# A change to a kernel

A Trainium2 kernel in raw Bass for eight cores. Each change is traced through the code before it is run; then its result is given, and at the end why.

## The inputs

From the reference program:

~~~python
D_MODEL = 1024
BATCH = 1
SEQ = 512
DEPTH = 1
HEAD_DIM = 64
ROPE_THETA = 10000.0
EPS = 1e-6
SWA_Q_HEADS = 8
SWA_KV_HEADS = 2
SWA_WINDOW = 128
SWA_BLOCK = 128
MOBA_HEADS = 8
MOBA_BLOCK = 256
MOBA_TOPK = 3
MOBA_Q_CHUNK = 16
GLA_HEADS = 4
GLA_DK = 64
GLA_DV = 128
GLA_GATE_RANK = 16
GLA_TAU = 16.0
GLA_CHUNK = 64
N_BRANCH = 3
SWA_WIDTH = SWA_Q_HEADS * HEAD_DIM
MOBA_WIDTH = MOBA_HEADS * HEAD_DIM
GLA_WIDTH = GLA_HEADS * GLA_DV
D_FF = -(-8 * D_MODEL // (3 * 256)) * 256
IN_SIZES = (
    SWA_Q_HEADS * HEAD_DIM, SWA_KV_HEADS * HEAD_DIM, SWA_KV_HEADS * HEAD_DIM,
    MOBA_HEADS * HEAD_DIM, MOBA_HEADS * HEAD_DIM, MOBA_HEADS * HEAD_DIM,
    GLA_HEADS * GLA_DK, GLA_HEADS * GLA_DK, GLA_HEADS * GLA_DV,
    GLA_GATE_RANK, GLA_HEADS * GLA_DV,
    N_BRANCH * D_MODEL,
)
D_IN = sum(IN_SIZES)
kernel_name = "hybrid_swa_moba_gla_block"
_drawn_inputs = setup_inputs
def setup_inputs(seed: int = 0) -> dict:
    key = jax.random.key(seed)
    ks = jax.random.split(key, 24)
    f32 = jnp.float32
    nrm = lambda k, shape, scale: jax.random.normal(k, shape, f32) * scale
    gain = lambda k, shape: 1.0 + 0.05 * jax.random.normal(k, shape, f32)
    return {
        "x": nrm(ks[0], (BATCH, SEQ, D_MODEL), 1.0),
        "positions": jnp.broadcast_to(jnp.arange(SEQ, dtype=jnp.int32), (BATCH, SEQ)),
        "attn_norm": gain(ks[1], (DEPTH, D_MODEL)),
        "w_in": nrm(ks[2], (DEPTH, D_MODEL, D_IN), D_MODEL ** -0.5),
        "swa_q_norm": gain(ks[3], (DEPTH, HEAD_DIM)),
        "swa_k_norm": gain(ks[4], (DEPTH, HEAD_DIM)),
        "swa_sinks": nrm(ks[5], (DEPTH, SWA_Q_HEADS), 0.5),
        "moba_q_norm": gain(ks[6], (DEPTH, HEAD_DIM)),
        "moba_k_norm": gain(ks[7], (DEPTH, HEAD_DIM)),
        "gla_w_alpha": nrm(ks[8], (DEPTH, GLA_GATE_RANK, GLA_HEADS * GLA_DK), GLA_GATE_RANK ** -0.5),
        "gla_b_alpha": nrm(ks[9], (DEPTH, GLA_HEADS * GLA_DK), 0.1),
        "gla_out_norm": gain(ks[10], (DEPTH, GLA_DV)),
        "w_branch_swa": nrm(ks[11], (DEPTH, SWA_WIDTH, D_MODEL), SWA_WIDTH ** -0.5),
        "w_branch_moba": nrm(ks[12], (DEPTH, MOBA_WIDTH, D_MODEL), MOBA_WIDTH ** -0.5),
        "w_branch_gla": nrm(ks[13], (DEPTH, GLA_WIDTH, D_MODEL), GLA_WIDTH ** -0.5),
        "w_out": nrm(ks[14], (DEPTH, D_MODEL, D_MODEL), D_MODEL ** -0.5),
        "ffn_norm": gain(ks[15], (DEPTH, D_MODEL)),
        "w_ffn_gate": nrm(ks[16], (DEPTH, D_MODEL, D_FF), D_MODEL ** -0.5),
        "w_ffn_up": nrm(ks[17], (DEPTH, D_MODEL, D_FF), D_MODEL ** -0.5),
        "w_ffn_down": nrm(ks[18], (DEPTH, D_FF, D_MODEL), D_FF ** -0.5),
    }
def setup_inputs(seed=0):
    import zlib
    import numpy as np
    out = dict(_drawn_inputs(seed))
    spreads = {}
    factors = {'swa_q_norm': 8.0,
     'swa_k_norm': 8.0,
     'swa_sinks': 200.0,
     'moba_q_norm': 8.0,
     'moba_k_norm': 8.0,
     'gla_b_alpha': 3.664,
     'gla_out_norm': 2.91}
    for name, (base, spread) in spreads.items():
        noise = np.random.default_rng([zlib.crc32(name.encode()), seed]).standard_normal(out[name].shape)
        drawn = base * np.exp(spread * noise) if base else spread * noise
        out[name] = __import__('jax').numpy.asarray(drawn.astype(out[name].dtype))
    for name, factor in factors.items():
        out[name] = (out[name] * factor).astype(out[name].dtype)
    return out
~~~

## The kernel

This version passes the check below. Parts that the changes do not touch are left out, as marked.

~~~python
from contextlib import ExitStack
import numpy as np
import concourse.bass as bass
from concourse import mybir
F32 = mybir.dt.float32
F32R = mybir.dt.float32r
BF16 = mybir.dt.bfloat16
I32 = mybir.dt.int32
ALU = mybir.AluOpType
ACT = mybir.ActivationFunctionType
AX_X = mybir.AxisListType.X
NCORES = 8
P = 128
D = 1024
S = 512
OWN = S // NCORES
T = S // P
K = D // P
HD = 64
HEADS = 8
KV = 2
PAIRS = HEADS // 2
GH, GDK, GDV = 4, 64, 128
GK = GH * GDK
RANK = 16
F = 2816
FH = F // 2
FK = F // P
WIN = 2 * P
EPS = 1e-6
NEG = -1e30
PAST = S - OWN
C_QA, C_KA, C_VA, C_QB, C_KB, C_VB = 0, 512, 640, 768, 1280, 1792
C_QG, C_KG, C_VG, C_LOW, C_R, C_GATE = 2304, 2560, 2816, 3328, 3344, 3856
KGA_W = GK + RANK
PANELS = [("kga", K, KGA_W, 4, 2), ("kb", K, 512, 4, 2), ("q", K, 1024, 0, 2), ("gate0", K, 1024, 0, 2),
# ... lines 37 to 40 left out
FW = [512, 512, FH - 1024]
# ... lines 42 to 44 left out
CHUNK = 8192
SLOTS = 11
MORE_SLOTS = [("rope", ("gate1", 2)), ("keys_T", ("gate1", 4)), ("linear_values", ("gate2", 4)), ("decays", ("gate2", 4)),
              ("first_rests", ("vb", 0)), ("first_rows", ("vb", 0)), ("last_rests", ("vb", K - 1)),
              ("last_rows", ("vb", K - 1)), ("probabilities", ("br2", 2))]
MORE_SLOT = {}
ALL_SLOTS = SLOTS
# ... lines 52 to 54 left out
CHUNKS = []
AT = {}
STEP = {}
DONE = {}
CHUNK_STEP = []
# ... lines 60 to 76 left out
STREAM = _off
KV_STEPS = [(name, k, w) for name, kt, w, blocks, _ in PANELS if blocks for k in range(kt)]
KV_AT = {(name, k): n for n, (name, k, w) in enumerate(KV_STEPS)}
HI_RING = 4
PLACE = []
AT_ONCE = -1
# ... lines 83 to 90 left out
    _s, _dep = _free.pop(0)
    _uses[_s] += 1
    PLACE.append((_s, _uses[_s], _dep))
XT_AFTER = {0: (1, 2), 1: (3, 4), 2: (5, 6), 3: (7,)}
WARM_UP = 8
COLS = [slice(0, 256), slice(256, 512)]
HALVES_ORDER = [0, 1, 4, 5, 2, 3, 6, 7]
SS_Q = T * HEADS
Q_FG, Q_GQ, Q_GKB, Q_GKA, Q_SINK, Q_GLAG, NQ = 0, 8, 72, 136, 200, 204, 205
def build_layer(nc, x_T, x_own, pos, attn_gain, small_in, w_alpha, key_bias, weights, out):
    ctx = ExitStack()
    with ctx:
        def sem(name):
            return ctx.enter_context(nc.semaphore(name))
        R_RING = 16512
        R_H = R_RING + SLOTS * CHUNK
        R_WHI = R_H + 2 * K * S * 4
        R_ROPE = R_WHI + HI_RING * 2048
        R_LA = R_ROPE + 8192
        R_KB = R_LA + 8192
        R_VG = R_KB + T * 512 * 4
        R_REST = R_VG + T * 512 * 4
        assert K * S * 2 == CHUNK
        def at(name, shape, dt, offset):
            return nc.alloc_sbuf_tensor_at(name, shape, dt, offset=offset)
        R_VB = R_REST
        R_KGA = R_VB + T * 512 * 4
        R_KT = R_KGA + T * GK * 4
# ... lines 119 to 133 left out
        ropa = at("ropa", [P, 2, HEADS, HD], F32, R_ROPE)
        ropb = at("ropb", [P, 2, HEADS, HD], F32, R_ROPE + 4096)
        kmask = at("kmask", [P, S], F32, R_LA)
        la = at("la", [P, T + 2, GK], F32, R_LA)
        sp = at("sp", [P, T, GK], F32, R_LA + 4096)
        ex = at("ex", [P, T, GK], F32, R_LA + 4096)
        ang = at("ang", [P, 3, T + 1, HD // 2], F32, R_LA + 4096)
        turns = at("turns", [P, T + 1, HD // 2], F32, R_LA + 4096 + 1920)
        invf = at("invf", [P, HD // 2], F32, R_LA + 4096 + 2560)
        xT = at("xT", [P, K, S], F32, R_KB)
        kb = at("kb", [P, T, HEADS, HD], F32, R_KB)
        vg = at("vg", [P, T, 512], F32, R_VG)
        off = [R_REST]
        def small(name, shape, dt=F32):
            n = 1
            for v in shape[1:]:
                n *= v
            t = at(name, shape, dt, off[0])
            off[0] += -(-n * (2 if dt == BF16 else 4) // 32) * 32
            return t
# ... lines 154 to 170 left out
        R_KAT = off[0]
        kaT = small("kaT", [P, WIN])
        yaT = at("yaT", [P, PAIRS, OWN], F32, R_KAT)
        R_QT = off[0]
# ... lines 175 to 178 left out
        hO = small("hO", [P, K, OWN])
# ... lines 180 to 184 left out
        R_LOW = off[0]
        alT = small("alT", [P, P])
        low = small("low", [P, T, 32])
        wal = small("wal", [P, GK])
        sr = at("sr", [P, 2 * GDV], F32, R_LOW)
        ycT = at("ycT", [P, GH, OWN], F32, R_LOW + 1024)
        R_CTK = off[0]
        ctk = small("ctk", [P, T, HD])
        stk = small("stk", [P, T, HD])
        tg2 = at("tg2", [P, 512], F32, R_CTK)
        cta = small("cta", [P, 2, HD])
        sta = small("sta", [P, 2, HD])
        ctq = small("ctq", [P, HD])
        stq = small("stq", [P, HD])
        gcol = small("gcol", [P, K])
        posi = small("posi", [P, T + 1], I32)
        posf = small("posf", [P, T + 1])
        sm = small("sm", [P, NQ])
        mask_m = small("mask_m", [P, S], BF16)
        mask_w = small("mask_w", [P, WIN], BF16)
        ident = small("ident", [P, P])
# ... lines 206 to 208 left out
        ones = small("ones", [P, P])
# ... lines 210 to 218 left out
        rr = small("rr", [P, 9])
# ... lines 220 to 225 left out
        qn = qf[:, :].rearrange("p (h d) -> p h d", d=HD)
        PS = ctx.enter_context(nc.psum_tensor("PS", [P, 8, 512], F32))
        w_landed = [sem(f"w_landed{s}") for s in range(ALL_SLOTS)]
        xT_landed = [sem(f"xT_landed{n}") for n in range(K)]
        gain_landed, pos_landed, small_landed = sem("gain_landed"), sem("pos_landed"), sem("small_landed")
        r_ready, r2_ready = sem("r_ready"), sem("r2_ready")
        bias_landed, own_landed = sem("bias_landed"), sem("own_landed")
        out_landed = [sem(f"out_landed{n}") for n in range(2)]
        pe_steps = sem("pe_steps")
        hi_done, lo_done = sem("hi_done"), sem("lo_done")
        act_seq, dve_seq, pool_seq = sem("act_seq"), sem("dve_seq"), sem("pool_seq")
        consts, freqs, ones_set = sem("consts"), sem("freqs"), sem("ones_set")
# ... lines 238 to 265 left out
        BANK = {"q": 0, "gate0": 1, "gate1": 0, "rqg": 4, "gate2": 0, "br0": 4, "br2": 3, "br1": 7, "out": 3,
                "fg0": 4, "fu0": 5, "fg1": 6, "fu1": 7, "fg2": 0, "fu2": 1, "down": 4}
        KV_BANK = {"kga": (0, 1, 2, 3), "kb": (4, 5, 6, 7), "kva": (0, 0), "vg": (6, 7, 1, 5), "vb": (6, 7, 1, 5)}
        PM_BANK = (6, 7, 1, 5)
        PMT_BANK = (3, 0, 2, 4)
        PW_BANK = (2, 3)
        T_BANK = (2, 0)
        BANK2 = {"br1": 5, "out": 6}
        def rows_of(i, h):
            half = h if i < 2 else 1 - h
            return slice(half * OWN, (half + 1) * OWN)
        def slot_of(name, k, c0, c1):
            chunk, first = AT[name, k]
            return ring[PLACE[chunk][0]][:, first + c0:first + c1]
        def lo_of(name, k, w):
            chunk, first = AT[name, k]
            return ring_lo[PLACE[chunk][0]][:, first:first + w]
        def landed(engine, name, k):
            chunk, first = AT[name, k]
            if first == 0:
                s, use, _ = PLACE[chunk]
                engine.wait_ge(w_landed[s], 16 * use)
        @block.sync
        def _(sp_):
            def load_xT(k):
                sp_.dma_start(xT[:, k, :], x_T[k, :, :]).then_inc(xT_landed[k], 16)
            load_xT(0)
            for i, (first, cols) in enumerate(CHUNKS):
                s, use, dep = PLACE[i]
                if dep != AT_ONCE:
                    sp_.wait_ge(pe_steps, CHUNK_STEP[dep])
                if dep == AT["vb", 0][0] and PLACE[i - 1][2] != dep:
                    sp_.dma_start(x_ab[:, :], x_own).then_inc(own_landed, 16)
                src = bass.AP(weights.tensor, first, [[cols, P], [1, cols]])
                sp_.dma_start(ring[s][:, 0:cols], src).then_inc(w_landed[s], 16)
                for k in XT_AFTER.get(i, ()):
                    load_xT(k)
                if i == 5:
                    sp_.dma_start(sm[:, :], small_in).then_inc(small_landed, 16)
                    sp_.dma_start(wal[:, :], w_alpha).then_inc(small_landed, 16)
            for n, c in enumerate(COLS):
                sp_.wait_ge(y_final, n + 1)
                sp_.dma_start(out[:, c], x_ab[:, c]).then_inc(out_landed[n], 16)
            for n in range(2):
                sp_.wait_ge(out_landed[n], 16)
        @block.gpsimd
        def _(pool):
            G = nc.gpsimd
            seq = [0]
            def link(ins):
                seq[0] += 1
                ins.then_inc(pool_seq, 1)
                pool.wait_ge(pool_seq, seq[0])
            def keep(tile, op, base, step, mult, fill):
                n = tile.shape[1]
                return G.affine_select(out=tile, in_=tile, compare_op=op, fill=fill, base=base,
                                       pattern=[[step, n]], channel_multiplier=mult)
            link(G.memset(ident[:, :], 0.0))
            keep(ident[:, :], ALU.not_equal, 0, -1, 1, 1.0).then_inc(consts, 1)
            after, own, past = raw_m[:, 0, :], raw_m[:, 1, :], raw_m[:, 3, :]
            G.memset(raw_m[:, 0:3, :], 1.0)
            G.memset(ctri[:, :], 1.0)
            G.memset(past, 0.0)
            G.memset(am[:, :, :], 0.0)
            link(G.memset(fold[:, :], 0.0))
            keep(after, ALU.is_gt, 0, -1, 1, 0.0)
            keep(own[:, 0:OWN], ALU.is_gt, 0, -1, 1, 0.0)
            keep(own[:, OWN:P], ALU.is_ge, OWN, 1, -1, 0.0)
            for d in (0, OWN, -OWN):
                link(keep(fold[:, :], ALU.not_equal, d, -1, 1, 1.0))
            link(G.memset(past[0:OWN, :], 1.0))
            link(G.memset(own[OWN:P, 0:OWN], 0.0))
            link(G.memset(own[0:OWN, OWN:P], 0.0))
            for h in range(2):
                link(keep(ctri[h * OWN:(h + 1) * OWN, :], ALU.is_ge, 0, 1, -1, 0.0))
            link(G.tensor_copy(identb[:, :], ident[:, :]))
            for n, m in enumerate((after_m, own_m, ones_r, past_m)):
                G.tensor_copy(m[:, :], raw_m[:, n, :])
            G.tensor_copy(cmask[:, :], ctri[:, :]).then_inc(consts, 1)
            pool.wait_ge(consts, 2)
            pool.wait_ge(bias_landed, 16)
            for h in range(2):
                rows = slice(h * OWN, (h + 1) * OWN)
                link(keep(kmask[rows, PAST:S], ALU.is_ge, 0, -1, 1, NEG))
            link(G.tensor_copy(mask_m[:, :], kmask[:, :]))
            for h in range(2):
                rows = slice(h * OWN, (h + 1) * OWN)
                link(keep(kmask[rows, S - WIN:S], ALU.is_gt, S - WIN - PAST + P, 1, -1, NEG))
            G.tensor_copy(mask_w[:, :], kmask[:, S - WIN:S]).then_inc(consts, 1)
        @block.scalar
        def _(act):
            A = nc.scalar.activation
            seq = [0]
            def link(ins):
                seq[0] += 1
                ins.then_inc(act_seq, 1)
                act.wait_ge(act_seq, seq[0])
            act.dma_start(gcol[:, :], attn_gain).then_inc(gain_landed, 16)
            act.dma_start(posi[:, :], pos).then_inc(pos_landed, 16)
            act.dma_start(kmask[:, :], key_bias.to_broadcast([P, S])).then_inc(bias_landed, 16)
            def round_hi(ns):
                for n in ns:
                    name, k, w = KV_STEPS[n]
                    landed(act, name, k)
                    if n >= HI_RING:
                        act.wait_ge(pe_steps, STEP[KV_STEPS[n - HI_RING][:2]])
                    A(whi[n % HI_RING][:, 0:w], slot_of(name, k, 0, w), ACT.Copy).then_inc(hi_done, 1)
            def steps(name):
                return range(KV_AT[name, 0], KV_AT[name, 0] + K)
            act.wait_ge(gain_landed, 16)
            for k in range(K):
                act.wait_ge(xT_landed[k], 16)
                A(hT_h[:, k, :], xT[:, k, :], ACT.Copy, scale=gcol[:, k:k + 1]).then_inc(hT_hi, 1)
                round_hi(steps("kga")[k:k + 1])
            for k in range(K):
                if k % 2 == 0:
                    round_hi(steps("kb")[k // 2:k // 2 + 1])
                sq = sq_a[:, k, :] if k < K // 2 else sq_b[:, k - K // 2, :]
                A(sq, xT[:, k, :], ACT.Square).then_inc(x_squared, 1)
            act.wait_ge(ang_ready, 1)
            A(ang[:, 0:2, :, :], ang[:, 0:2, :, :], ACT.Sin).then_inc(sin_done, 1)
# ... lines 387 to 389 left out
            for t in range(T):
                act.wait_ge(pe_steps, DONE["kb", t])
                A(kb[:, t, :, :], PS[:, KV_BANK["kb"][t], :].rearrange("p (h d) -> p h d", d=HD), ACT.Copy,
                  scale=rr[:, t:t + 1])
                A(kb_sq[:, t, :], PS[:, KV_BANK["kb"][t], :], ACT.Square, scale=rr[:, t:t + 1]).then_inc(kb_out, 1)
            round_hi(steps("kva")[:4])
            act.wait_ge(pe_steps, DONE["q", 0])
            A(qf[:, :], PS[:, 0, :], ACT.Copy, scale=rr[:, 4:5]).then_inc(q_out, 1)
            act.wait_ge(z_read, 1)
            last = A(sp[:, :, :], PS[:, 4:8, 0:GK], ACT.Abs)
            link(last)
            link(A(sp[:, :, :], sp[:, :, :], ACT.Exp, scale=-1.0))
            A(sp[:, :, :], sp[:, :, :], ACT.Ln, bias=1.0).then_inc(soft_done, 1)
            round_hi(steps("kva")[4:])
            act.wait_ge(la_ready, 1)
            A(la_h[:, :, :], la[:, :, :], ACT.Copy).then_inc(la_rounded, 1)
            def gate(b):
                act.wait_ge(pe_steps, DONE[f"gate{b}", 0])
                A(tg[b], PS[:, BANK[f"gate{b}"], :], ACT.Tanh, scale=rr[:, 5:6]).then_inc(gate_out, 1)
            gate(0)
            act.wait_ge(pe_steps, DONE["kva", 1])
            for t in range(2):
                A(kva[:, t, :], PS[:, 0, t * 2 * P:(t + 1) * 2 * P], ACT.Copy,
                  scale=rr[:, T - 2 + t:T - 1 + t]).then_inc(kva_out, 1)
            round_hi(steps("vg")[:4])
            act.wait_ge(pe_steps, DONE["rqg", 0])
            A(sr[:, :], PS[:, 4, 0:2 * GDV], ACT.Tanh, scale=rr[:, 5:6]).then_inc(r_tanh, 1)
            act.wait_ge(sums_done, 1)
            A(qex[0:OWN, :], PS[0:OWN, 5, 0:2 * GDK], ACT.Exp, scale=1 / 16).then_inc(qdecay_out, 1)
# ... lines 419 to 421 left out
            A(ex[0:OWN, 3, :], PS[0:OWN, 3, GK:2 * GK], ACT.Exp, scale=1 / 16)
            A(ex[OWN:P, 3, :], PS[OWN:P, 3, GK:2 * GK], ACT.Exp, scale=-1 / 16).then_inc(decay_done, 1)
            round_hi(steps("vg")[4:])
            for i in range(PAIRS):
                act.wait_ge(kT_T, i + 1)
                A(kT[:, i, :], PS[:, 2 + i % 2, :], ACT.Copy).then_inc(kT_out, 1)
            act.wait_ge(qT_T, 1)
            A(qT[:, :, :], PS[:, 0, :].rearrange("p (i n) -> p i n", i=PAIRS), ACT.Copy).then_inc(qT_out, 1)
            for t in range(T):
                act.wait_ge(pe_steps, DONE["vg", t])
                A(vg[:, t, :], PS[:, KV_BANK["vg"][t], :], ACT.Copy, scale=rr[:, t:t + 1]).then_inc(vg_out, 1)
            act.wait_ge(kdec_ready, 1)
            act.wait_ge(vg_out, T)
            A(vgo[:, :, :], vg[OWN:P, T - 1, :].rearrange("p (i e v) -> p i e v", e=2, v=GDV)[:, :, 0, :],
              ACT.Copy).then_inc(vgo_out, 1)
            round_hi(steps("vb")[:4])
            for n, i in enumerate((0, 2, 1, 3)):
# ... lines 439 to 466 left out
            for i in (0, 2):
                act.wait_ge(pm_T, i + 1)
                A(pmT[:, i, :, :], PS[:, PMT_BANK[i], :].rearrange("p (t n) -> p t n", t=T), ACT.Copy).then_inc(pm_out, 1)
            for t in range(T):
                act.wait_ge(pe_steps, DONE["vb", t])
                A(vb[:, t, :, :], PS[:, KV_BANK["vb"][t], :].rearrange("p (h d) -> p h d", d=HD), ACT.Copy,
                  scale=rr[:, t:t + 1]).then_inc(vb_out, 1)
            for n in range(2):
                act.wait_ge(m_T, n + 1)
                rows = PS[:, T_BANK[n], 0:4 * OWN].rearrange("p (k h n) -> p k h n", h=2, n=OWN)
                for half in range(2):
                    k = 4 * half + 2 * n
                    A(mT[:, k:k + 2, :], rows[:, :, half, :], ACT.Copy, scale=0.5).then_inc(m_out, 1)
            act.wait_ge(x2_ready, 2)
            A(th[:, :], x_ab[:, :], ACT.Square, accum_out=ss[:, 0:1]).then_inc(x2_sq, 1)
            act.wait_ge(r2_ready, 1)
            for g in range(3):
                act.wait_ge(pe_steps, DONE[f"fg{g}", 0])
                if g:
                    act.wait_ge(f_half, g)
                A(th[:, 0:FW[g]], PS[:, BANK[f"fg{g}"], 0:FW[g]], ACT.Tanh, scale=rr[:, 7:8]).then_inc(f_tanh, 1)
        @block.vector
        def _(dve):
            V = nc.vector
            seq = [0]
            def link(ins):
                seq[0] += 1
                ins.then_inc(dve_seq, 1)
                dve.wait_ge(dve_seq, seq[0])
            FACTOR = 64 / 9
            def mean_square(rows, a, n, scale):
                link(V.tensor_scalar(rv[rows, a:n], ss[rows, a:n], FACTOR * scale, FACTOR * EPS, ALU.mult, ALU.add))
            def rsqrt(rows, a, n):
                v, y, u = rv[rows, a:n], ry[rows, a:n], ru[rows, a:n]
                link(V.tensor_scalar(y.bitcast(I32), v.bitcast(I32), 1, None, ALU.logical_shift_right))
                link(V.tensor_scalar(y.bitcast(I32), y.bitcast(I32), -1.0, float(0x5F3759DF), ALU.mult, ALU.add))
                link(V.tensor_tensor(u, y, y, ALU.mult))
                link(V.scalar_tensor_tensor(u, u, -0.5, v, ALU.mult, ALU.mult))
                link(V.scalar_tensor_tensor(y, u, 1.5, y, ALU.add, ALU.mult))
                link(V.tensor_tensor(u, y, y, ALU.mult))
                link(V.tensor_tensor(u, u, v, ALU.mult))
                link(V.scalar_tensor_tensor(u, u, -10 / 3, u, ALU.add, ALU.mult))
                link(V.scalar_tensor_tensor(y, u, 5.0, y, ALU.add, ALU.mult))
            every = slice(0, P)
            half = HD // 2
            V.memset(ones[:, :], 1.0).then_inc(ones_set, 1)
            V.memset(low[:, :, :], 1.0)
            for n in range(half):
                last = V.memset(invf[:, n:n + 1], float(np.float32(10000.0) ** np.float32(-2.0 * n / HD)))
            last.then_inc(freqs, 1)
            def split_lo(ns):
                for n in ns:
                    name, k, w = KV_STEPS[n]
                    dve.wait_ge(hi_done, n + 1)
                    V.tensor_tensor(lo_of(name, k, w), slot_of(name, k, 0, w), whi[n % HI_RING][:, 0:w].bitcast(F32),
                                    ALU.subtract).then_inc(lo_done, 1)
            def steps(name):
                return range(KV_AT[name, 0], KV_AT[name, 0] + K)
            def angles():
                dve.wait_ge(pos_landed, 16)
                dve.wait_ge(freqs, 1)
                link(V.tensor_copy(posf[:, :], posi[:, :]))
                a0 = ang[:, 2, :, :]
                full = [P, T + 1, half]
                link(V.tensor_tensor(a0, posf[:, :].unsqueeze(2).to_broadcast(full),
                                     invf[:, :].unsqueeze(1).to_broadcast(full), ALU.mult))
                magic = 1.5 * 2.0 ** 23
                two_pi = 2.0 * np.pi
                c1 = 6.28125
                c2 = float(np.float32(np.round((two_pi - c1) * 2 ** 22) / 2 ** 22))
                c3 = float(np.float32(two_pi - c1 - c2))
                for n, (turn, shift) in enumerate(((0.25, np.pi / 2), (0.0, 0.0))):
                    r, q = ang[:, n, :, :], turns[:, :, :]
                    link(V.tensor_scalar(q, a0, 1.0 / two_pi, turn, ALU.mult, ALU.add))
                    link(V.tensor_scalar(q, q, magic, None, ALU.add))
                    link(V.tensor_scalar(q, q, magic, None, ALU.subtract))
                    link(V.scalar_tensor_tensor(r, q, -c1, a0, ALU.mult, ALU.add))
                    link(V.scalar_tensor_tensor(r, q, -c2, r, ALU.mult, ALU.add))
                    link(V.scalar_tensor_tensor(r, q, -c3, r, ALU.mult, ALU.add))
                    link(V.tensor_scalar(r, r, float(shift), 3.1415925, ALU.add, ALU.min))
                    last = V.tensor_scalar(r, r, -3.1415925, None, ALU.max)
                    last.then_inc(ang_ready, 1) if n else link(last)
                    split_lo(steps("kb")[2 + n:3 + n])
            def tables():
                dve.wait_ge(small_landed, 32)
                dve.wait_ge(sin_done, 1)
                link(V.tensor_scalar(sm[:, Q_GQ:Q_GQ + HD], sm[:, Q_GQ:Q_GQ + HD], HD ** -0.5, None, ALU.mult))
                V.tensor_scalar(nsink[:, :], sm[:, Q_SINK:Q_SINK + PAIRS], -1.0, None, ALU.mult)
                V.tensor_scalar(sm[:, Q_GLAG:Q_GLAG + 1], sm[:, Q_GLAG:Q_GLAG + 1], 0.5, None, ALU.mult)
                for ct, st_, g, rows in ((ctk[:, :, :], stk[:, :, :], Q_GKB, slice(0, T)),
                                         (cta[:, :, :], sta[:, :, :], Q_GKA, slice(T - 2, T)),
                                         (ctq[:, :].unsqueeze(1), stq[:, :].unsqueeze(1), Q_GQ, slice(T, T + 1))):
                    n = rows.stop - rows.start
                    for h0 in (0, half):
                        gain = sm[:, g + h0:g + h0 + half].unsqueeze(1).to_broadcast([P, n, half])
                        V.tensor_tensor(ct[:, :, h0:h0 + half], ang[:, 0, rows, :], gain, ALU.mult)
                        last = V.tensor_tensor(st_[:, :, h0:h0 + half], ang[:, 1, rows, :], gain, ALU.mult)
                    link(last)
                    last = V.tensor_scalar(st_[:, :, half:HD], st_[:, :, half:HD], -1.0, None, ALU.mult)
                    last.then_inc(tables_done, 1) if g == Q_GQ else link(last)
                dve.wait_ge(tables_done, 1)
            def rope(xs, a, b, ct, st_, n, heads, done, at_=0):
                full = [P, n, heads, HD]
                rs = ry[:, at_:at_ + n * heads].rearrange("p (t h) -> p t h", t=n).unsqueeze(3).to_broadcast(full)
                link(V.tensor_tensor(xs, xs, rs, ALU.mult))
                V.tensor_tensor(a, xs, ct.unsqueeze(2).to_broadcast(full), ALU.mult)
                link(V.tensor_tensor(b, xs, st_.unsqueeze(2).to_broadcast(full), ALU.mult))
                V.tensor_tensor(xs[:, :, :, 0:half], a[:, :, :, 0:half], b[:, :, :, half:HD], ALU.add)
                V.tensor_tensor(xs[:, :, :, half:HD], a[:, :, :, half:HD], b[:, :, :, 0:half],
                                ALU.add).then_inc(done, 1)
            dve.wait_ge(gain_landed, 16)
            for k in range(K):
                dve.wait_ge(hT_hi, k + 1)
                V.scalar_tensor_tensor(hT_l[:, k, :], xT[:, k, :], gcol[:, k:k + 1], hT_h[:, k, :].bitcast(F32),
                                       ALU.mult, ALU.subtract).then_inc(hT_lo, 1)
                split_lo(steps("kga")[k:k + 1])
            V.tensor_tensor(hO[:, :, :], xT[:, :, PAST:S], gcol[:, :].unsqueeze(2).to_broadcast([P, K, OWN]),
                            ALU.mult).then_inc(hO_ready, 1)
            split_lo(steps("kb")[0:2])
            angles()
# ... lines 587 to 596 left out
            V.tensor_scalar(rr[:, 5:6], ry[:, T:T + 1], 0.5, None, ALU.mult)
            V.tensor_scalar(rr[:, 6:7], ry[:, T:T + 1], GDK ** -0.5, None, ALU.mult).then_inc(r_ready, 1)
            dve.wait_ge(r_ready, 1)
            for t in range(T):
                dve.wait_ge(pe_steps, DONE["kga", t])
                V.tensor_scalar(kga[:, t, :], PS[:, t, 0:GK], rr[:, t:t + 1], None, ALU.mult).then_inc(kga_out, 1)
            V.tensor_tensor(low[:, :, 32 - RANK:], PS[:, 0:T, GK:KGA_W],
                            rr[:, 0:T].unsqueeze(2).to_broadcast([P, T, RANK]), ALU.mult).then_inc(kga_out, 1)
            tables()
            dve.wait_ge(low_T, 1)
# ... lines 607 to 612 left out
            dve.wait_ge(z_done, 1)
            V.tensor_scalar(la[:, 0:T, :], PS[:, 4:8, 0:GK], 0.0, None, ALU.min).then_inc(z_read, 1)
            dve.wait_ge(q_out, 1)
            link(V.tensor_tensor(ropa[:, 0, :, :], qn, qn, ALU.mult))
# ... lines 617 to 628 left out
            def rope_keys(n):
                t0 = 2 * n
                rope(kb[:, t0:t0 + 2, :, :], ropa[:, :, :, :], ropb[:, :, :, :], ctk[:, t0:t0 + 2, :],
                     stk[:, t0:t0 + 2, :], 2, HEADS, kb_roped, HEADS * t0)
                dve.wait_ge(kb_roped, n + 1)
# ... lines 634 to 708 left out
            def half_whole(name, n):
                if n == 0:
                    dve.wait_ge(half_done[name], 1)
                    return PS[:, BANK[name], 0:256]
                dve.wait_ge(pe_steps, DONE[name, 0])
                return PS[:, BANK2[name], 0:256]
# ... lines 715 to 753 left out
        def _(pe):
# ... lines 755 to 763 left out
                    def product(j, part):
                        rows = slice(blocks[j] * P, (blocks[j] + 1) * P)
                        c0 = j * w if shared else 0
                        weights_ = lo_of(name, k, w) if part == 2 else whi[n % HI_RING][:, 0:w]
                        return mm(PS[:, KV_BANK[name][j], c0:c0 + w], (hT_l if part == 1 else hT_h)[:, k, rows], weights_,
                                  start=k == 0 and part == 0 and not (shared and j), stop=k == K - 1 and part == 2,
                                  skip_group_check=shared)
                    def wait_for(part):
                        if part == 0:
                            pe.wait_ge(hi_done, n + 1)
                            if rows_hi:
                                pe.wait_ge(rows_hi, k + 1)
                        if part == 1 and rows_lo:
                            pe.wait_ge(rows_lo, k + 1)
                        if part == 2:
                            pe.wait_ge(lo_done, n + 1)
# ... lines 780 to 797 left out
            def pair_panel(name, rowsT, free=None, kt=K, ready=None, ks=None):
                w = next(p[2] for p in PANELS if p[0] == name)
                a = w // 2
                for k in ks or range(kt):
                    landed(pe, name, k)
                    if k == 0 and free:
                        free()
                    if ready:
                        ready(k)
                    lhs = rowsT[:, k, :]
                    mm(PS[0:OWN, BANK[name], 0:a], lhs, slot_of(name, k, 0, a), start=k == 0, stop=k == kt - 1)
                    mm(PS[OWN:P, BANK[name], 0:a], lhs, slot_of(name, k, a, w), start=k == 0,
                       stop=k == kt - 1).then_inc(pe_steps, 1)
            def half_panel(name, rowsT, n, ks, kt=K, ready=None):
                for k in ks:
# ... lines 813 to 821 left out
                    elif k == kt - 1:
                        last.then_inc(half_done[name], 1)
            pe.wait_ge(ones_set, 1)
            for _ in range(WARM_UP):
                mm(PS[:, 7, 0:P], ones[:, :], ones[:, :], start=True, stop=True)
            kv_panel("kga", range(T), rows_hi=hT_hi, rows_lo=hT_lo)
            def sums_of_squares(k):
                if k != 5:
                    return
                pe.wait_ge(sq_added, 1)
                for t in range(T):
                    mm(PS[:, 0, KGA_W + t:KGA_W + t + 1], sq_a[:, 0, t * P:(t + 1) * P], ones[:, 0:1], start=True,
                       stop=True)
                for h in range(2):
                    last = mm(PS[h * OWN:(h + 1) * OWN, 0, KGA_W + T:KGA_W + T + 1], sq_a[:, 0, PAST:S], ones[:, 0:1],
                              start=True, stop=True)
                last.then_inc(x_sums, 1)
# ... lines 839 to 842 left out
            pe.wait_ge(hO_ready, 1)
            pair_panel("q", hO)
            pe.wait_ge(low_out, 1)
            pe.wait_ge(small_landed, 32)
            pe.wait_ge(kb_out, T)
            for t in range(T):
                r = slice(32 * t, 32 * t + 32)
# ... lines 850 to 852 left out
            kv_panel("kva", (T - 2, T - 1), lambda j: pe.wait_ge(q_out, 1))
            pair_panel("rqg", hO, free=lambda: pe.wait_ge(soft_done, 1))
            pe.wait_ge(la_split, 1)
            for t, terms in enumerate([[(after_m, 0), (ones_r, T + 1)], [(after_m, 1), (ones_r, T)],
# ... lines 857 to 863 left out
            def keys_T(pairs):
                pe.wait_ge(kb_roped, 2)
                for i in pairs:
                    if i < 2:
                        pe.wait_ge(decay_done, 1)
                    else:
                        pe.wait_ge(kT_out, i - 1)
                    for t in range(T):
                        last = tr(PS[:, 2 + i % 2, t * P:(t + 1) * P], kb[:, t, 2 * i:2 * i + 2, :]
                                  .rearrange("p h d -> p (h d)"), ident[:, :])
                    last.then_inc(kT_T, 1)
            def queries_T():
                pe.wait_ge(q_roped, 1)
                pe.wait_ge(kva_out, 2)
                for i in range(PAIRS):
                    last = tr(PS[:, 0, i * P:(i + 1) * P], qf[:, i * P:(i + 1) * P], ident[:, :])
                last.then_inc(qT_T, 1)
            def beside_linear_values(k):
                if k == 4:
                    keys_T((0, 1))
                if k == 5:
                    keys_T((2, 3))
                if k == 6:
                    queries_T()
            def linear_values_free(j):
                if j == 2:
                    pe.wait_ge(gate_out, 1)
                if j == 3:
                    pe.wait_ge(qdecay_out, 1)
            kv_panel("vg", range(T), linear_values_free, beside_linear_values)
            pair_panel("gate1", hO, free=lambda: pe.wait_ge(qT_out, 1), ks=range(0, 2))
            pe.wait_ge(r_read, 1)
            pe.wait_ge(ka_roped, 1)
# ... lines 897 to 918 left out
            def window(i):
                return PS[:, PW_BANK[i // 2], (i % 2) * WIN:(i % 2 + 1) * WIN]
# ... lines 921 to 973 left out
            def probabilities_T(i):
                pe.wait_ge(m_probs, i + 1)
                for t in range(T):
                    last = tr(PS[:, PMT_BANK[i], t * P:(t + 1) * P], pm[:, i, t * P:(t + 1) * P], ident[:, :])
                last.then_inc(pm_T, 1)
# ... lines 979 to 1009 left out
            def rows_T(src, bank, n, c0=0, first=0):
                for j in range(first, n):
                    last = tr(PS[:, bank, j * P:(j + 1) * P], src[:, c0 + j * P:c0 + (j + 1) * P], ident[:, :])
                return last
            def merged_T(n):
                pe.wait_ge(merged, n + 1)
                rows_T(mrg, T_BANK[n], 2, 256 * n).then_inc(m_T, 1)
            def second_T(n):
                pe.wait_ge(x2_ready, n + 1)
                rows_T(x_ab, T_BANK[n], 2, 256 * n).then_inc(h2_T, 1)
# ... lines 1020 to 1035 left out
            def hidden_T(g):
                pe.wait_ge(f_ready, g + 1)
                if g == 2:
                    pe.wait_ge(f_out, 1)
                rows_T(act_f, 2 + g % 2, FW[g] // P, 512 * g).then_inc(f_T, 1)
            def second_ready(k):
                if k == 0:
                    pe.wait_ge(h2_out, 2)
                if k == 1:
                    second_T(1)
                if k == 4:
                    pe.wait_ge(h2_out, 4)
            pair_panel("fg0", hO_halves, ready=second_ready)
            pe.wait_ge(x2_sq, 1)
            mm(PS[:, 1, 0:1], fold[:, :], ss[:, 0:1], start=True, stop=True).then_inc(x2_sum, 1)
            pair_panel("fu0", hO_halves)
            pair_panel("fg1", hO_halves)
# ... lines 1053 to 1057 left out
            def hidden_ready(k):
                if k == 0:
                    pe.wait_ge(f_out, 1)
                if k == 8:
                    hidden_T(2)
                    pe.wait_ge(f_out, 2)
                if k == 16:
                    pe.wait_ge(f_out, 3)
            pair_panel("down", OrderedRows(aT, DOWN_ORDER), kt=FK, ready=hidden_ready)
class OrderedRows:
    def __init__(self, tile, order):
        self.tile, self.order = tile, order
    def __getitem__(self, key):
        return self.tile[key[0], self.order[key[1]], key[2]]
DOWN_ORDER = [h * 11 + j for g in (range(0, 4), range(4, 8), range(8, 11)) for h in range(2) for j in g]
def head_order(w):
    return w.reshape(-1, 2, PAIRS, HD).transpose(0, 2, 1, 3).reshape(-1, HEADS * HD)
# ... lines 1075 to 1103 left out
def build_program():
    nc = bass.Bass("TRN2", target_bir_lowering=False)
    def arg(name, shape, dt=F32, kind="ExternalInput"):
        return nc.dram_tensor(name, shape, dt, kind=kind).ap()
    build_layer(nc, arg("in_x_T", [K, P, S]), arg("in_x_own", [P, 512]),
                arg("in_pos", [P, T + 1], I32), arg("in_attn_gain", [P, K]), arg("in_small", [P, NQ]),
                arg("in_w_alpha", [P, GK]),
                arg("in_key_bias", [1, S]), arg("in_weights", [STREAM]), arg("out", [P, 512], kind="ExternalOutput"))
    return nc
def kernel(x, positions, attn_norm, w_in, swa_q_norm, swa_k_norm, swa_sinks, moba_q_norm, moba_k_norm,
           gla_w_alpha, gla_b_alpha, gla_out_norm, w_branch_swa, w_branch_moba, w_branch_gla, w_out,
           ffn_norm, w_ffn_gate, w_ffn_up, w_ffn_down):
    from concourse.bass_utils import run_bass_kernel_spmd
    a = lambda v: np.ascontiguousarray(np.asarray(v))
    rows = lambda v, n: np.repeat(a(v).reshape(1, -1), n, 0)
    x, positions = a(x)[0], a(positions)[0]
    weights = stream(a(w_in)[0], [a(w_branch_swa)[0], a(w_branch_moba)[0], a(w_branch_gla)[0]], a(w_out)[0],
                     a(w_ffn_gate)[0], a(w_ffn_up)[0], a(w_ffn_down)[0])
    halves = lambda v: np.repeat(a(v).reshape(2, -1), OWN, 0)
    sinks = halves(swa_sinks)
    sinks[:, 2:] = sinks[::-1, 2:]
    packed = np.concatenate([
        a(ffn_norm).reshape(K, P).T, np.concatenate([rows(swa_q_norm, OWN), rows(moba_q_norm, OWN)], 0),
        rows(moba_k_norm, P), rows(swa_k_norm, P), sinks, a(gla_out_norm).reshape(P, 1)], 1)
    w_alpha = np.zeros((T, 32, GK), np.float32)
    w_alpha[:, 0] = a(gla_b_alpha)[0]
    w_alpha[:, 32 - RANK:] = a(gla_w_alpha)[0]
    w_alpha = w_alpha.reshape(P, GK)
    x_padded = np.concatenate([np.zeros((PAST, D), x.dtype), x], 0)
    pos_padded = np.concatenate([np.zeros((PAST,), positions.dtype), positions], 0)
    maps = []
    for c in range(NCORES):
        own = slice(c * OWN, (c + 1) * OWN)
        seen = slice(c * OWN, c * OWN + S)
        pos = np.concatenate([pos_padded[seen].reshape(T, P), np.tile(positions[own], 2).reshape(1, P)], 0)
        bias = np.zeros((1, S), np.float32)
        bias[0, 0:PAST - c * OWN] = NEG
        maps.append({
            "in_x_T": a(x_padded[seen].T.reshape(K, P, S)),
            "in_x_own": a(x[own].reshape(OWN, 2, 512).transpose(1, 0, 2).reshape(P, 512)),
            "in_pos": a(pos.T), "in_attn_gain": a(a(attn_norm).reshape(K, P).T), "in_small": packed,
            "in_w_alpha": w_alpha, "in_key_bias": bias, "in_weights": weights})
    res = run_bass_kernel_spmd(build_program(), maps, core_ids=list(range(NCORES)))
    out = np.empty((1, S, D), np.float32)
    for c in range(NCORES):
        out[0, c * OWN:(c + 1) * OWN] = res.results[c]["out"].reshape(2, OWN, 512).transpose(1, 0, 2).reshape(OWN, D)
    return out
~~~

## The check

Each version is built for the chip and then run in the instruction-level simulator with its race detector on. The run must end, and the outputs must be finite and agree with the reference within bounds. A version can fail by a data race, a semaphore race, a deadlock, NaN or inf, wrong values, a read of memory that it has not written, or a refusal by the build. The simulator fills memory that was never written with NaN and refuses most reads of bytes that still belong to an earlier tile.

## Change 1, to the kernel above

~~~diff
--- before.py
+++ after.py
@@ -91,13 +91,15 @@
     _s, _dep = _free.pop(0)
     _uses[_s] += 1
     PLACE.append((_s, _uses[_s], _dep))
-XT_AFTER = {0: (1, 2), 1: (3, 4), 2: (5, 6), 3: (7,)}
-WARM_UP = 8
+HEAD = 16
+X_PIECES = [(0, 1), (1, 3), (3, 5), (5, 8)]
+X_PIECE = {k: n for n, (a, b) in enumerate(X_PIECES) for k in range(a, b)}
+WARM_UP = 10
 COLS = [slice(0, 256), slice(256, 512)]
 HALVES_ORDER = [0, 1, 4, 5, 2, 3, 6, 7]
 SS_Q = T * HEADS
-Q_FG, Q_GQ, Q_GKB, Q_GKA, Q_SINK, Q_GLAG, NQ = 0, 8, 72, 136, 200, 204, 205
-def build_layer(nc, x_T, x_own, pos, attn_gain, small_in, w_alpha, key_bias, weights, out):
+Q_FG, Q_GQ, Q_GKB, Q_GKA, Q_SINK, Q_GLAG, NS = 0, 8, 72, 136, 200, 204, 208
+def build_layer(nc, x_head, x_T, x_own, small_in, weights, out):
     ctx = ExitStack()
     with ctx:
         def sem(name):
@@ -134,6 +136,7 @@
         ropa = at("ropa", [P, 2, HEADS, HD], F32, R_ROPE)
         ropb = at("ropb", [P, 2, HEADS, HD], F32, R_ROPE + 4096)
         kmask = at("kmask", [P, S], F32, R_LA)
+        column = at("column", [P, S], F32, R_LA + 2048)
         la = at("la", [P, T + 2, GK], F32, R_LA)
         sp = at("sp", [P, T, GK], F32, R_LA + 4096)
         ex = at("ex", [P, T, GK], F32, R_LA + 4096)
@@ -141,6 +144,10 @@
         turns = at("turns", [P, T + 1, HD // 2], F32, R_LA + 4096 + 1920)
         invf = at("invf", [P, HD // 2], F32, R_LA + 4096 + 2560)
         xT = at("xT", [P, K, S], F32, R_KB)
+        head = at("head", [P, HEAD + S], F32, R_KB - HEAD * 4)
+        gcol = at("gcol", [P, K], F32, R_KB - HEAD * 4)
+        posi = at("posi", [P, T + 1], I32, R_KB - HEAD * 4 + 4 * K)
+        unseen = at("unseen", [P, 1], F32, R_KB - HEAD * 4 + 4 * (K + T + 1))
         kb = at("kb", [P, T, HEADS, HD], F32, R_KB)
         vg = at("vg", [P, T, 512], F32, R_VG)
         off = [R_REST]
@@ -185,7 +192,6 @@
         R_LOW = off[0]
         alT = small("alT", [P, P])
         low = small("low", [P, T, 32])
-        wal = small("wal", [P, GK])
         sr = at("sr", [P, 2 * GDV], F32, R_LOW)
         ycT = at("ycT", [P, GH, OWN], F32, R_LOW + 1024)
         R_CTK = off[0]
@@ -196,10 +202,10 @@
         sta = small("sta", [P, 2, HD])
         ctq = small("ctq", [P, HD])
         stq = small("stq", [P, HD])
-        gcol = small("gcol", [P, K])
-        posi = small("posi", [P, T + 1], I32)
         posf = small("posf", [P, T + 1])
-        sm = small("sm", [P, NQ])
+        smalls = at("smalls", [P, NS + GK], F32, off[0])
+        sm = small("sm", [P, NS])
+        wal = small("wal", [P, GK])
         mask_m = small("mask_m", [P, S], BF16)
         mask_w = small("mask_w", [P, WIN], BF16)
         ident = small("ident", [P, P])
@@ -226,10 +232,10 @@
         qn = qf[:, :].rearrange("p (h d) -> p h d", d=HD)
         PS = ctx.enter_context(nc.psum_tensor("PS", [P, 8, 512], F32))
         w_landed = [sem(f"w_landed{s}") for s in range(ALL_SLOTS)]
-        xT_landed = [sem(f"xT_landed{n}") for n in range(K)]
-        gain_landed, pos_landed, small_landed = sem("gain_landed"), sem("pos_landed"), sem("small_landed")
+        xT_landed = [sem(f"xT_landed{n}") for n in range(len(X_PIECES))]
+        small_landed = sem("small_landed")
         r_ready, r2_ready = sem("r_ready"), sem("r2_ready")
-        bias_landed, own_landed = sem("bias_landed"), sem("own_landed")
+        own_landed = sem("own_landed")
         out_landed = [sem(f"out_landed{n}") for n in range(2)]
         pe_steps = sem("pe_steps")
         hi_done, lo_done = sem("hi_done"), sem("lo_done")
@@ -287,8 +293,13 @@
                 engine.wait_ge(w_landed[s], 16 * use)
         @block.sync
         def _(sp_):
-            def load_xT(k):
-                sp_.dma_start(xT[:, k, :], x_T[k, :, :]).then_inc(xT_landed[k], 16)
+            def load_xT(n):
+                k0, k1 = X_PIECES[n]
+                if n == 0:
+                    sp_.dma_start(head[:, :], x_head).then_inc(xT_landed[n], 16)
+                else:
+                    src = bass.AP(x_T.tensor, (k0 - 1) * P * S, [[(k1 - k0) * S, P], [1, (k1 - k0) * S]])
+                    sp_.dma_start(xT[:, k0:k1, :].rearrange("p k s -> p (k s)"), src).then_inc(xT_landed[n], 16)
             load_xT(0)
             for i, (first, cols) in enumerate(CHUNKS):
                 s, use, dep = PLACE[i]
@@ -298,11 +309,10 @@
                     sp_.dma_start(x_ab[:, :], x_own).then_inc(own_landed, 16)
                 src = bass.AP(weights.tensor, first, [[cols, P], [1, cols]])
                 sp_.dma_start(ring[s][:, 0:cols], src).then_inc(w_landed[s], 16)
-                for k in XT_AFTER.get(i, ()):
-                    load_xT(k)
-                if i == 5:
-                    sp_.dma_start(sm[:, :], small_in).then_inc(small_landed, 16)
-                    sp_.dma_start(wal[:, :], w_alpha).then_inc(small_landed, 16)
+                if i + 1 < len(X_PIECES):
+                    load_xT(i + 1)
+                if i == 4:
+                    sp_.dma_start(smalls[:, :], small_in).then_inc(small_landed, 16)
             for n, c in enumerate(COLS):
                 sp_.wait_ge(y_final, n + 1)
                 sp_.dma_start(out[:, c], x_ab[:, c]).then_inc(out_landed[n], 16)
@@ -321,6 +331,7 @@
                 return G.affine_select(out=tile, in_=tile, compare_op=op, fill=fill, base=base,
                                        pattern=[[step, n]], channel_multiplier=mult)
             link(G.memset(ident[:, :], 0.0))
+            G.iota(column[:, :], pattern=[[1, S]], base=0, channel_multiplier=0, allow_small_or_imprecise_dtypes=True)
             keep(ident[:, :], ALU.not_equal, 0, -1, 1, 1.0).then_inc(consts, 1)
             after, own, past = raw_m[:, 0, :], raw_m[:, 1, :], raw_m[:, 3, :]
             G.memset(raw_m[:, 0:3, :], 1.0)
@@ -343,7 +354,8 @@
                 G.tensor_copy(m[:, :], raw_m[:, n, :])
             G.tensor_copy(cmask[:, :], ctri[:, :]).then_inc(consts, 1)
             pool.wait_ge(consts, 2)
-            pool.wait_ge(bias_landed, 16)
+            pool.wait_ge(xT_landed[0], 16)
+            link(G.tensor_scalar(kmask[:, :], column[:, :], unseen[:, 0:1], NEG, ALU.is_lt, ALU.mult))
             for h in range(2):
                 rows = slice(h * OWN, (h + 1) * OWN)
                 link(keep(kmask[rows, PAST:S], ALU.is_ge, 0, -1, 1, NEG))
@@ -360,9 +372,6 @@
                 seq[0] += 1
                 ins.then_inc(act_seq, 1)
                 act.wait_ge(act_seq, seq[0])
-            act.dma_start(gcol[:, :], attn_gain).then_inc(gain_landed, 16)
-            act.dma_start(posi[:, :], pos).then_inc(pos_landed, 16)
-            act.dma_start(kmask[:, :], key_bias.to_broadcast([P, S])).then_inc(bias_landed, 16)
             def round_hi(ns):
                 for n in ns:
                     name, k, w = KV_STEPS[n]
@@ -372,9 +381,10 @@
                     A(whi[n % HI_RING][:, 0:w], slot_of(name, k, 0, w), ACT.Copy).then_inc(hi_done, 1)
             def steps(name):
                 return range(KV_AT[name, 0], KV_AT[name, 0] + K)
-            act.wait_ge(gain_landed, 16)
+            act.wait_ge(ones_set, 1)
+            A(rr[:, 7:8], ones[:, 0:1], ACT.Copy)
             for k in range(K):
-                act.wait_ge(xT_landed[k], 16)
+                act.wait_ge(xT_landed[X_PIECE[k]], 16)
                 A(hT_h[:, k, :], xT[:, k, :], ACT.Copy, scale=gcol[:, k:k + 1]).then_inc(hT_hi, 1)
                 round_hi(steps("kga")[k:k + 1])
             for k in range(K):
@@ -523,7 +533,7 @@
             def steps(name):
                 return range(KV_AT[name, 0], KV_AT[name, 0] + K)
             def angles():
-                dve.wait_ge(pos_landed, 16)
+                dve.wait_ge(xT_landed[0], 16)
                 dve.wait_ge(freqs, 1)
                 link(V.tensor_copy(posf[:, :], posi[:, :]))
                 a0 = ang[:, 2, :, :]
@@ -548,7 +558,7 @@
                     last.then_inc(ang_ready, 1) if n else link(last)
                     split_lo(steps("kb")[2 + n:3 + n])
             def tables():
-                dve.wait_ge(small_landed, 32)
+                dve.wait_ge(small_landed, 16)
                 dve.wait_ge(sin_done, 1)
                 link(V.tensor_scalar(sm[:, Q_GQ:Q_GQ + HD], sm[:, Q_GQ:Q_GQ + HD], HD ** -0.5, None, ALU.mult))
                 V.tensor_scalar(nsink[:, :], sm[:, Q_SINK:Q_SINK + PAIRS], -1.0, None, ALU.mult)
@@ -574,7 +584,6 @@
                 V.tensor_tensor(xs[:, :, :, 0:half], a[:, :, :, 0:half], b[:, :, :, half:HD], ALU.add)
                 V.tensor_tensor(xs[:, :, :, half:HD], a[:, :, :, half:HD], b[:, :, :, 0:half],
                                 ALU.add).then_inc(done, 1)
-            dve.wait_ge(gain_landed, 16)
             for k in range(K):
                 dve.wait_ge(hT_hi, k + 1)
                 V.scalar_tensor_tensor(hT_l[:, k, :], xT[:, k, :], gcol[:, k:k + 1], hT_h[:, k, :].bitcast(F32),
@@ -843,7 +852,7 @@
             pe.wait_ge(hO_ready, 1)
             pair_panel("q", hO)
             pe.wait_ge(low_out, 1)
-            pe.wait_ge(small_landed, 32)
+            pe.wait_ge(small_landed, 16)
             pe.wait_ge(kb_out, T)
             for t in range(T):
                 r = slice(32 * t, 32 * t + 32)
@@ -1105,10 +1114,8 @@
     nc = bass.Bass("TRN2", target_bir_lowering=False)
     def arg(name, shape, dt=F32, kind="ExternalInput"):
         return nc.dram_tensor(name, shape, dt, kind=kind).ap()
-    build_layer(nc, arg("in_x_T", [K, P, S]), arg("in_x_own", [P, 512]),
-                arg("in_pos", [P, T + 1], I32), arg("in_attn_gain", [P, K]), arg("in_small", [P, NQ]),
-                arg("in_w_alpha", [P, GK]),
-                arg("in_key_bias", [1, S]), arg("in_weights", [STREAM]), arg("out", [P, 512], kind="ExternalOutput"))
+    build_layer(nc, arg("in_x_head", [P, HEAD + S]), arg("in_x_T", [(K - 1) * P * S]), arg("in_x_own", [P, 512]),
+                arg("in_small", [P, NS + GK]), arg("in_weights", [STREAM]), arg("out", [P, 512], kind="ExternalOutput"))
     return nc
 def kernel(x, positions, attn_norm, w_in, swa_q_norm, swa_k_norm, swa_sinks, moba_q_norm, moba_k_norm,
            gla_w_alpha, gla_b_alpha, gla_out_norm, w_branch_swa, w_branch_moba, w_branch_gla, w_out,
@@ -1124,7 +1131,8 @@
     sinks[:, 2:] = sinks[::-1, 2:]
     packed = np.concatenate([
         a(ffn_norm).reshape(K, P).T, np.concatenate([rows(swa_q_norm, OWN), rows(moba_q_norm, OWN)], 0),
-        rows(moba_k_norm, P), rows(swa_k_norm, P), sinks, a(gla_out_norm).reshape(P, 1)], 1)
+        rows(moba_k_norm, P), rows(swa_k_norm, P), sinks, a(gla_out_norm).reshape(P, 1),
+        np.zeros((P, 3), np.float32)], 1)
     w_alpha = np.zeros((T, 32, GK), np.float32)
     w_alpha[:, 0] = a(gla_b_alpha)[0]
     w_alpha[:, 32 - RANK:] = a(gla_w_alpha)[0]
@@ -1136,13 +1144,14 @@
         own = slice(c * OWN, (c + 1) * OWN)
         seen = slice(c * OWN, c * OWN + S)
         pos = np.concatenate([pos_padded[seen].reshape(T, P), np.tile(positions[own], 2).reshape(1, P)], 0)
-        bias = np.zeros((1, S), np.float32)
-        bias[0, 0:PAST - c * OWN] = NEG
+        x_T = x_padded[seen].T.reshape(K, P, S)
+        head = np.concatenate([a(attn_norm).reshape(K, P).T, a(pos.T).astype(np.int32).view(np.float32),
+                               np.full((P, HEAD - K - T - 1), PAST - c * OWN, np.float32), x_T[0]], 1)
+        pieces = [x_T[k0:k1].transpose(1, 0, 2).reshape(-1) for k0, k1 in X_PIECES[1:]]
         maps.append({
-            "in_x_T": a(x_padded[seen].T.reshape(K, P, S)),
+            "in_x_head": a(head), "in_x_T": np.concatenate(pieces),
             "in_x_own": a(x[own].reshape(OWN, 2, 512).transpose(1, 0, 2).reshape(P, 512)),
-            "in_pos": a(pos.T), "in_attn_gain": a(a(attn_norm).reshape(K, P).T), "in_small": packed,
-            "in_w_alpha": w_alpha, "in_key_bias": bias, "in_weights": weights})
+            "in_small": np.concatenate([packed, w_alpha], 1), "in_weights": weights})
     res = run_bass_kernel_spmd(build_program(), maps, core_ids=list(range(NCORES)))
     out = np.empty((1, S, D), np.float32)
     for c in range(NCORES):
~~~

### Trace

1. Hunks in order.
   - Constants: `HEAD`, `X_PIECES` and `X_PIECE` replace `XT_AFTER`; `WARM_UP` becomes 10; `NQ` 205 becomes `NS` 208.
   - Tiles: `column` at R_LA+2048; `head` and `gcol` at R_KB-64, `posi` and `unseen` at R_KB-64 plus 32 and 52 bytes.
   - `wal` leaves its place between `low` and `R_CTK`. `gcol` and `posi` leave the small region. `smalls` spans `sm` and `wal`.
   - Semaphores: four `xT_landed`; `gain_landed`, `pos_landed` and `bias_landed` removed.
   - Sync: loads by pieces; one `smalls` load at i==4.
   - Pool: `iota`, then `tensor_scalar` builds `kmask`.
   - ACT: three DMAs removed; one Copy into `rr[:, 7:8]`; waits go through `X_PIECE`.
   - DVE and PE: waits renamed, `small_landed` 32 to 16.
   - Host: packing to match.

2. `head` is HEAD+S = 528 floats = 2112 bytes from R_KB-64. It ends at R_KB+2048, exactly the end of `xT[:, 0, :]`. Host columns: 8 gains, 5 positions, 16-8-5 = 3 copies of PAST-64c, then `x_T[0]`. `gcol` is at 0, `posi` at byte 32, `unseen` at byte 52, so the views match. Integer bits survive because nothing casts them.

3. Pieces: n=1 is (1,3), source offset 0, 1024 elements per partition. n=2 is (3,5), offset 2·P·S. n=3 is (5,8), offset 4·P·S, 1536 per partition, ending at 7·P·S = (K-1)·P·S. The host's `transpose(1, 0, 2)` puts the partition first. Loads follow chunks 0, 1 and 2. ACT at k=0 waits on piece 0, at k=4 on piece 2, at k=7 on piece 3, each for a dedicated 16.

4. Which waits went with `gain_landed`? ACT's read of `gcol` follows `xT_landed[0]` at k=0. DVE's follows `hT_hi` k+1, which ACT raises after that landing. `angles()` waits `xT_landed[0]` itself, and Pool's read of `unseen` does too.

5. Do the 64 header bytes meet another tile? R_KB-64 = R_LA+8128, the last 16 floats of `sp` and `ex`. `ang`, `turns` and `invf` end at R_LA+4096+2688 and do not touch them. ACT first writes `sp` after `z_read` and after `DONE["q", 0]`, which follows `hO_ready` on PE. The DVE readers of `gcol` and `posi` are therefore done. Pool's read of `unseen` comes before its write of `kmask`. `la` covers `kmask`, but the wait that holds `la` back until Pool's masks finish would be in left-out lines 607 to 612, so this point stays open.

6. Is `column` safe on Pool? The `iota` is not linked, but each Q7 core is strictly FIFO and later instructions are linked and waited on before `tensor_scalar`. That instruction reads SBUF only, with an fp32 pointer scalar and an immediate. For c=0, columns below 448 get NEG; for c=7 none do. Bytes R_LA+2048 to 4096 lie below `ang`; the address of `raw_m` is left out.

7. `A(rr[:, 7:8], ones[:, 0:1], ACT.Copy)` follows `ones_set`. ACT then raises `hT_hi` in FIFO order before any later DVE statistics, so the dummy write precedes real data.

8. `smalls`: `sm` takes 208·4 = 832 bytes, a multiple of 32, and `wal` follows at +832 for 1024 bytes. 464·4 = 1856 covers both. One DMA gives 16, which both consumers now await.

9. Removing `wal` from its old place moves what follows. What else was laid there? The unchanged lines are:
   `sr = at("sr", [P, 2 * GDV], F32, R_LOW)`
   `ycT = at("ycT", [P, GH, OWN], F32, R_LOW + 1024)`
   From R_LOW, `alT` is 128·4 = 512 bytes and `low` is 4·32·4 = 512 bytes. `wal` was 256·4 = 1024 bytes at R_LOW+1024, exactly the bytes `ycT` (4·64·4 = 1024) reused. With `wal` gone, `R_CTK = off[0]` is R_LOW+1024. So `ycT` now covers [R_CTK, R_CTK+1024), the whole of `ctk`, and the first half of `tg2 = at("tg2", [P, 512], F32, R_CTK)`, which spans 2048 bytes.

10. Do lifetimes keep `ycT` and `ctk` apart? `ctk` is read by `rope_keys` on DVE. `keys_T` waits `kb_roped` 2 during the `vg` panel, before any linear-attention output exists, so this overlap may be harmless.

11. Do lifetimes keep `ycT` and `tg2` apart? By its shape `ycT` is the four-step row operand of the gated linear branch `br2`; its writer and reader lines are left out. `gate(b)` writes `tg[b]` after `DONE[f"gate{b}", 0]`, and by name `tg2` is `tg[2]`, the factor for that branch's result. So `tg2` must hold from the tanh until the merge, while `ycT` must hold until PE finishes `br2`, before that merge. They could share bytes only if the tanh came after the last `br2` step.

12. Can the tanh be that late? `gate2` sits in PSUM bank 0, and `PMT_BANK[1]` is 0, so `probabilities_T(1)` needs that bank emptied. `("probabilities", ("br2", 2))` indicates the probability tiles are released with the chunk that holds step 2 of `br2`. `gate(2)` on ACT falls in lines 439 to 466, before the printed `pm_T` waits. Both tiles thus appear live together, and one write destroys data of the other: `ycT` loses its heads to gate values, or the first half of the gate is replaced by `ycT`.

13. Are the two writes ordered? The `ycT` writer is unseen. The `("linear_values", ("gate2", 4))` entry puts linear-attention output around `gate2`, the same time as the tanh. The printed tanh waits only for PE's `DONE`, with no wait on a reader or writer of `ycT`, because formerly they shared nothing. ACT's `tg2` write against a DVE write or PE read of `ycT` is then probably unordered. If hidden waits order them by accident, one tile is still read after the other has taken its bytes, a read that the simulator can refuse.

14. Weighing: the transfers, header views, masks and counts check out where printed. The address clash in step 9 is certain; its lifetime conflict is a strong inference. The likeliest first report is an unordered access to the bytes shared by `ycT` and `tg2`; wrong values is second. A pass would need `ycT` dead before `tg2` is written, which the bank and release tables contradict. The forecast is a data race.

Verdict before the run: it fails with a data race (chance of passing: 8 in 100).

### Result

The version was refused by the build.

~~~text
AssertionError: SBUF tensor unseen_110 offset=163956 not aligned to 32
  line 1155, in kernel: res = run_bass_kernel_spmd(build_program(), maps, core_ids=list(range(NCORES)))
  line 1117, in build_program: build_layer(nc, arg("in_x_head", [P, HEAD + S]), arg("in_x_T", [(K - 1) * P * S]), arg("in_x_own", [P, 512]),
  line 150, in build_layer: unseen = at("unseen", [P, 1], F32, R_KB - HEAD * 4 + 4 * (K + T + 1))
  line 117, in at: return nc.alloc_sbuf_tensor_at(name, shape, dt, offset=offset)
~~~

## Trying a fix

The message is about placement: `unseen` was asked for at byte 163956, which is not a multiple of 32. Its line gives `R_KB - HEAD * 4 + 4 * (K + T + 1)`, that is `R_KB` - 64 + 52. So `head` and `gcol` start at 163904 = 32 · 5122 and `posi` 32 bytes later; both are aligned. Step 2 found byte 52 but tested only that the views match. The transfer needs the value right after the positions, so a repair should read that column as a slice of `head` and allocate nothing. A slice need only be aligned to its four-byte element. The build stopped before the clash of step 9 could show: `ycT` still lies at `R_LOW + 1024`, which is now `R_CTK`, under `ctk` and `tg2`. It must follow `wal`, whose bytes it reused before, to the new place.

~~~diff
--- before.py
+++ after.py
@@ -148,5 +148,5 @@
         gcol = at("gcol", [P, K], F32, R_KB - HEAD * 4)
         posi = at("posi", [P, T + 1], I32, R_KB - HEAD * 4 + 4 * K)
-        unseen = at("unseen", [P, 1], F32, R_KB - HEAD * 4 + 4 * (K + T + 1))
+        unseen = head[:, K + T + 1:K + T + 2]
         kb = at("kb", [P, T, HEADS, HD], F32, R_KB)
         vg = at("vg", [P, T, 512], F32, R_VG)
@@ -194,5 +194,4 @@
         low = small("low", [P, T, 32])
         sr = at("sr", [P, 2 * GDV], F32, R_LOW)
-        ycT = at("ycT", [P, GH, OWN], F32, R_LOW + 1024)
         R_CTK = off[0]
         ctk = small("ctk", [P, T, HD])
@@ -206,4 +205,5 @@
         smalls = at("smalls", [P, NS + GK], F32, off[0])
         sm = small("sm", [P, NS])
+        ycT = at("ycT", [P, GH, OWN], F32, off[0])
         wal = small("wal", [P, GK])
         mask_m = small("mask_m", [P, S], BF16)
~~~

The slice allocates nothing, so the refused placement is gone, and Pool reads the same host column after `xT_landed[0]`. `ycT` and `wal` again share exactly 1024 bytes, with the start 832 bytes after an aligned `sm`, and no space is added. Their old order in time should carry over. The remaining risk is in what the build never reached: `column` against the left-out place of `raw_m`, and the wait that holds `la` back from Pool's masks. A pass is likely. Chance of passing: 85 in 100.

The patched version read memory that it had not written, or went out of bounds.

~~~text
RuntimeError: Attempt to read data for sbuf tensor xT_106 (id: 69) accessed memory that's potentially conflicting with
  - head_107 (line 117, 
~~~

### A second try, on top of the first

The first fault is gone: the build now accepts every placement, and the run reaches another fault that the refusal hid. The message, which is cut after `head_107 (line 117,`, says that a read through `xT` meets bytes held by `head`. Piece 0 is written by `sp_.dma_start(head[:, :], x_head)`, whose last 2048 bytes are `xT[:, 0, :]`, and ACT reads them through `xT`, a separate allocation. Sharing an address does not make written data belong to the second tensor. The change set this off by loading through `head` and reading through others. The same slip stands at `gcol` and `posi`, and at `sm` and `wal`, which are loaded through `smalls`. A repair must give each load and its readers one allocation: `head` should cover the header and all of x, `smalls` should be allocated once, and the other names should be views.

~~~diff
--- before.py
+++ after.py
@@ -144,8 +144,8 @@
         turns = at("turns", [P, T + 1, HD // 2], F32, R_LA + 4096 + 1920)
         invf = at("invf", [P, HD // 2], F32, R_LA + 4096 + 2560)
-        xT = at("xT", [P, K, S], F32, R_KB)
-        head = at("head", [P, HEAD + S], F32, R_KB - HEAD * 4)
-        gcol = at("gcol", [P, K], F32, R_KB - HEAD * 4)
-        posi = at("posi", [P, T + 1], I32, R_KB - HEAD * 4 + 4 * K)
+        head = at("head", [P, HEAD + K * S], F32, R_KB - HEAD * 4)
+        xT = head[:, HEAD:HEAD + K * S].rearrange("p (k s) -> p k s", s=S)
+        gcol = head[:, 0:K]
+        posi = head[:, K:K + T + 1].bitcast(I32)
         unseen = head[:, K + T + 1:K + T + 2]
         kb = at("kb", [P, T, HEADS, HD], F32, R_KB)
@@ -203,8 +203,8 @@
         stq = small("stq", [P, HD])
         posf = small("posf", [P, T + 1])
-        smalls = at("smalls", [P, NS + GK], F32, off[0])
-        sm = small("sm", [P, NS])
-        ycT = at("ycT", [P, GH, OWN], F32, off[0])
-        wal = small("wal", [P, GK])
+        ycT = at("ycT", [P, GH, OWN], F32, off[0] + 4 * NS)
+        smalls = small("smalls", [P, NS + GK])
+        sm = smalls[:, 0:NS]
+        wal = smalls[:, NS:NS + GK]
         mask_m = small("mask_m", [P, S], BF16)
         mask_w = small("mask_w", [P, WIN], BF16)
@@ -297,8 +297,8 @@
                 k0, k1 = X_PIECES[n]
                 if n == 0:
-                    sp_.dma_start(head[:, :], x_head).then_inc(xT_landed[n], 16)
+                    sp_.dma_start(head[:, 0:HEAD + S], x_head).then_inc(xT_landed[n], 16)
                 else:
                     src = bass.AP(x_T.tensor, (k0 - 1) * P * S, [[(k1 - k0) * S, P], [1, (k1 - k0) * S]])
-                    sp_.dma_start(xT[:, k0:k1, :].rearrange("p k s -> p (k s)"), src).then_inc(xT_landed[n], 16)
+                    sp_.dma_start(head[:, HEAD + k0 * S:HEAD + k1 * S], src).then_inc(xT_landed[n], 16)
             load_xT(0)
             for i, (first, cols) in enumerate(CHUNKS):
~~~

Each load now writes the same allocation that its readers name. Addresses, byte counts and semaphore counts stay, and the position bits are reinterpreted without a cast. `smalls` takes 1856 bytes, as `sm` and `wal` did together. The risks are a left-out use that needs a tensor rather than a view, and later reads of `sm` after `ycT` has taken over the `wal` bytes of the same allocation. Ownership kept by bytes would allow those reads, so a pass is likely. Chance of passing: 80 in 100.

The patched version passed the check.

The passing run confirms the two repairs together; the patched version was not run on a chip. The patch cures the build's refusal and gives up no transfer. For the second fault it only changes which allocation the loads and readers name: the bytes of x, of the header and of the small inputs keep their addresses and their order, so that part answers the simulator's record of who holds the bytes. No run tested the `ycT`, `sm` or `wal` edits alone. "It must follow `wal`" is too strong: any 1024 bytes free during the life of `ycT` would do, such as a `small` allocation of its own, if they fit. That the old order of `wal` and `ycT` carries over rests on left-out lines, where `ycT` is written and read. "The transfer needs the value right after the positions" is too strong as well: the host puts the same value in all three columns after the positions, at bytes 52, 56 and 60, though none of these is a multiple of 32.

## Why change 1 failed

The deciding rule, that the offset of an SBUF tensor placed by `nc.alloc_sbuf_tensor_at(name, shape, dt, offset=offset)`, as `at` calls it here, must be a multiple of 32, comes from the message. The Trainium skill's SBUF page asks an operand only to start at a multiple of its element size, so the allocator's rule for a tensor is stricter than that rule for an operand. The kernel before the change had no `unseen`; its mask bias came by DMA into `kmask`.

The second rule comes from the simulator's refusal: for most reads, data written to SBUF through one allocation must be read through that allocation or a view of it. An equal address is not enough. Before the change each of these loads named the tensor that its readers used, `xT[:, k, :]`, `gcol`, `posi`, `sm` or `wal`, so no reader crossed from one allocation to another.

On a chip. The build refuses this version, so no program exists and nothing reaches a chip.

The trace in hindsight. Step 2 went wrong. It worked out "`unseen` at byte 52, so the views match" and tested only the layout against the host's packing. That assumed that any 4-byte address may name a tensor, and that tensors placed over `head` are views of it. Step 6 then checked the read of `unseen` as an operand, and no step checked its allocation. Step 14 repeated the error when it counted the header views among what checks out. Step 8 likewise took one DMA through `smalls` to serve the separate tensors `sm` and `wal`.

Steps 9 to 13 named another overlap. The arithmetic of step 9 holds: with `wal` moved, `ycT` at `R_LOW + 1024` falls on `R_CTK`, where `ctk` and `tg2` begin. The patched version does not have this overlap, because `ycT` again covers the bytes of `wal`. Whether it would have raced was not run: the first run was refused at the build, and the first try had already moved `ycT` before anything ran. Steps 12 and 13 placed `gate(2)` and the writer of `ycT` from names and left-out lines, which is too little for a forecast of a data race with only 8 chances in 100 of passing.

To carry over. When a change packs several small tensors into one transfer and gives each its own fixed SBUF offset, work out every offset in bytes and test it against the allocator's 32-byte rule before tracing any ordering. Then check that each reader names the allocation that the transfer wrote, or a slice of it. A slice of one aligned tensor was accepted here at an address that is a multiple of 4 but not of 32, where a separate tensor was refused.
